# A change to a kernel

A Trainium2 kernel in raw Bass. Each change is traced through the code before it is run; then its result is given, and at the end why.

## The inputs

From the reference program:

~~~python
D_MODEL = 1024
BATCH = 1
SEQ = 256
DEPTH = 2
HEAD_DIM = 64
ATTN_WIDTH = D_MODEL // 2
N_Q_HEADS = ATTN_WIDTH // HEAD_DIM
N_KV_HEADS = 2
GQA_GROUP = N_Q_HEADS // N_KV_HEADS
KV_WIDTH = N_KV_HEADS * HEAD_DIM
WINDOW = 128
BLOCK = 128
N_BUCKETS = 32
MAX_DISTANCE = 128
SSM_GROUP_CH = 16
SSM_WIDTH = D_MODEL // 2
SSM_GROUPS = SSM_WIDTH // SSM_GROUP_CH
SSM_STATE = 64
DT_MIN = 1e-3
DT_MAX = 1e-1
N_BRANCHES = 2
IN_COLS = ATTN_WIDTH + 2 * KV_WIDTH + SSM_WIDTH + N_BRANCHES * D_MODEL
D_FF = 2816
N_EXPERTS = 8
TOP_K = 2
D_FF_EXPERT = 3584
N_DENSE = (DEPTH + 1) // 2
N_MOE = DEPTH // 2
PLE_DIM = 256
DEEPNORM_ALPHA = (2 * DEPTH) ** 0.25
DEEPNORM_BETA = (8 * DEPTH) ** -0.25
LN_EPS = 1e-5
NEG_INF = -1e30
kernel_name = "hybrid_swa_s5_moe_deepnorm"
~~~

The reference program's inputs, by name, type and shape:

~~~text
x: float32 [1, 256, 1024]
p: float32 [2, 1, 256, 256]
rel_bias: float32 [32, 8]
w_in: float32 [2, 1024, 3328]
attn_sinks: float32 [2, 8]
ssm_lambda_re: float32 [2, 32, 64]
ssm_lambda_im: float32 [2, 32, 64]
ssm_log_dt: float32 [2, 32]
ssm_b_re: float32 [2, 32, 64, 16]
ssm_b_im: float32 [2, 32, 64, 16]
ssm_c_re: float32 [2, 32, 16, 64]
ssm_c_im: float32 [2, 32, 16, 64]
ssm_d: float32 [2, 512]
w_glu: float32 [2, 512, 512]
b_glu: float32 [2, 512]
w_branch_attn: float32 [2, 512, 1024]
w_branch_ssm: float32 [2, 512, 1024]
w_out: float32 [2, 1024, 1024]
ln1_g: float32 [2, 1024]
ln1_b: float32 [2, 1024]
ffn_w_gate_up: float32 [1, 1024, 5632]
ffn_w_down: float32 [1, 2816, 1024]
moe_router: float32 [1, 1024, 8]
moe_w_gate_up: float32 [1, 8, 1024, 7168]
moe_w_down: float32 [1, 8, 3584, 1024]
ple_w_proj: float32 [2, 256, 1024]
ple_w_gate: float32 [2, 1024, 1024]
ln2_g: float32 [2, 1024]
ln2_b: float32 [2, 1024]
~~~

## The kernel

This version passes the check below. Parts that the changes do not touch are left out, as marked.

~~~python
from contextlib import ExitStack
import numpy as np
import concourse.bass as bass
from concourse import mybir
F32 = mybir.dt.float32
F32R = mybir.dt.float32r
I32 = mybir.dt.int32
U32 = mybir.dt.uint32
ALU = mybir.AluOpType
ACT = mybir.ActivationFunctionType
AX = mybir.AxisListType.X
P = 128
D = 1024
SEQ = 256
DEPTH = 2
KD = D // P
NB = SEQ // P
HEADS, HD, BUCKETS = 8, 64, 32
AW = 512
KA = AW // P
SG, SCH, SST = 32, 16, 64
CL = 4
NC = SEQ // CL
ST = SG * SST // P
DFF, DFE, NE, PLE = 2816, 3584, 8, 256
ALPHA = (2 * DEPTH) ** 0.25
EPS = 1e-5
NEG = -1e30
UNIT = 2048
RING = 6
SPLIT = 3
# ... lines 32 to 38 stand in the diff
FREED_BY = {22: 18, 23: 19, 24: 20, 25: 20, 26: 21, 27: 21}
DENSE_UNITS = 27
FFN_UNITS = 3 * FSTEPS
EXPERT_UNITS = 6 * ESTEPS
MOE_BASE = 2 * DENSE_UNITS + FFN_UNITS
SHORT_LAPS = ((0, 3), (23, 26))
LAYER_UNITS = DENSE_UNITS + FFN_UNITS
GEMM_GROUPS = 24
UNIT_OF_GROUP = {0: 0, 1: 1, 2: 2, 3: 3, 4: 4, 6: 5, 7: 6, 8: 7, 9: 8, 10: 9, 11: 10, 12: 11, 14: 12, 15: 13, 19: 15, 23: 17}
PLACE_IN_FULL = {5: 1, 13: 2, 16: 3, 17: 4, 18: 5, 20: 6, 21: 7, 22: 8}
LATE_HI = {12: "ring4", 13: "ring5", 14: "late", 15: "ring4", 16: "ring5", 17: "norm", 18: "ring4", 19: "late", 20: "ring5", 21: "ring4"}
EARLY_HI = {i: ("ring4", "ring5", "early")[i % 3] for i in range(11)} | {11: "turns"}
ROUNDS = ((0, range(8)), (1, range(4)), (1, range(4, 8)))
HI_PLACE = ({i: p for i, p in (EARLY_HI | LATE_HI).items() if i >= FIRST_SPLIT}, EARLY_HI | LATE_HI)
EARLY = 4
WARM = 6
GELU_C = 0.7978845608028654
BIAS_W = 3 * P
def constants():
    import math
    c = np.zeros((P, 4 * P + 8), np.float32)
    c[:, 0:P] = np.eye(P)
    c[:, P:2 * P] = np.arange(P)[None, :]
    c[:, 2 * P:3 * P] = np.arange(P)[:, None] < np.arange(P)[None, :]
    c[:, 3 * P:4 * P] = 1.0
    c[:, 4 * P:] = np.arange(8)[None, :]
    hot = np.zeros((BUCKETS + 1, BIAS_W), np.float32)
    for m in range(BIAS_W):
        dist = 2 * P - 1 - m
        if not 0 <= dist < P:
            hot[BUCKETS, m] = NEG
            continue
        half = BUCKETS // 2
        large = half + int(np.float32(np.log(np.float32(max(dist, 1)) / np.float32(half)))
                           / np.float32(math.log(128 / half)) * np.float32(BUCKETS - half))
        hot[dist if dist < half else min(large, BUCKETS - 1), m] = 1.0
    return c, hot
def program(nc, x, xT_in, pT_in, relb, hot_in, const_in, angles, bc_in,
            prep, w_in, w_glu, w_ba, w_bs, w_out, ln_in, w_gu, w_dn, router, moe_gu, moe_dn,
            w_pp, w_pg, bias_scratch, out):
    ctx = ExitStack()
    with ctx:
        BASE, END = 16512, 229344
        top = [0]
        def place(name, shape, dt=F32, at=None):
            n = int(np.prod(shape[1:]))
            if at is None:
                at = top[0]
                top[0] += -(-n // 8) * 8
                assert BASE + 4 * top[0] <= END, (name, top[0])
            return nc.alloc_sbuf_tensor_at(name, shape, dt, offset=BASE + 4 * at)
        def sem(name):
            return ctx.enter_context(nc.semaphore(name))
        ring = place("ring", [P, RING, UNIT])
        ringr = place("ring_split", [P, RING, UNIT], F32R, at=0)
        xa_at = top[0]
        xa = place("xa", [P, NB, D])
        xb_at = top[0]
        xb = place("xb", [P, NB, D])
        xbl = place("xbl", [P, NB, D], F32R, at=xb_at)
        lnp_at = top[0]
        lnp = place("lnp", [P, 2, D])
        cst = place("cst", [P, 4 * P + 8])
        small = place("small", [P, 48, 32])
        pT_at = top[0]
        pT = place("pT", [P, 2, SEQ])
        posm, comb = (place(n, [P, NB, 2 * NE + 8], at=pT_at + SEQ + i * 64) for i, n in enumerate(("posm", "comb")))
        xT_at = top[0]
        xT = place("xT", [P, KD, SEQ])
        rth, rtl = place("rth", [P, KD, 8], F32R), place("rtl", [P, KD, 8], F32R)
        npass = place("npass", [1, 8], I32)
        bias_at = top[0]
        bias = place("bias", [P, HEADS, SEQ])
        arena_at = top[0]
        ARENA = (END - BASE) // 4 - arena_at
        arena = place("arena", [P, ARENA // 8 * 8])
        GIN_AT, PROD_AT, CPOW_AT, SHIFTED_AT, TURNS_AT, RAW_AT = 7936, 12544, 16640, 20736, 24832, 26880
        LATE_AT = SHIFTED_AT
        xTh = place("xTh", [P, KD, SEQ], F32R, at=xT_at)
        xbh = place("xbh", [P, NB, D], F32R, at=lnp_at)
# ... lines 119 to 247 left out
        hi_ready, lo_ready = sem("unit_hi_ready"), sem("unit_lo_ready")
# ... lines 249 to 253 left out
        x0_hi, x0_lo = sem("input_hi_ready"), sem("input_lo_ready")
# ... lines 255 to 338 left out
        def is_split(l, i):
            return l == 1 or i >= FIRST_SPLIT
        def split_index(u):
            return u - PLAIN_UNITS
        def split_used(eng, u, laps=0):
            eng.wait_ge(unit_used, u + 1 + laps)
        def slot_free(eng, u):
# ... lines 346 to 352 left out
            elif i >= MIXER_UNITS:
                if l:
                    eng.wait_ge(lo_ready, split_index(u - RING) + 1)
# ... lines 356 to 391 left out
        def make_lo(eng, u, laps=0):
            eng.wait_ge(hi_ready, split_index(u) + 1 + laps * RING)
            hi, lo = parts(u)
            eng.tensor_tensor(lo, ring[:, ring_slot(u), :], hi.bitcast(F32), ALU.subtract).then_inc(lo_ready, 1)
# ... lines 396 to 512 left out
        def _(sp):
# ... lines 514 to 520 left out
            def load(u, src, slot):
                if not isinstance(u, int):
                    if in_moe[0]:
                        sp.wait_ge(lo_ready, u - RING + 1 - PLAIN_UNITS)
# ... lines 525 to 613 left out
        def _(pe):
# ... lines 615 to 683 left out
            for l in range(DEPTH):
# ... lines 685 to 689 left out
                def project(kind):
                    u, g = state["u"], state["g"]
                    split = is_split(*of_layer(u))
                    if split:
                        if l == 0:
                            pe.wait_ge(x0_lo, 1)
                        pe.wait_ge(lo_ready, split_index(u) + 1)
# ... lines 697 to 821 left out
                pe.wait_ge(lo_ready, split_index(u) + 1)
# ... lines 823 to 835 left out
                def branch(b, c, n):
                    v = u + 2 * (c // 4) + n
                    hi, lo = ((aTh, aTl), (gsh, gsl))[n]
                    if c % 4 == 0:
                        pe.wait_ge(lo_ready, split_index(v) + 1)
# ... lines 841 to 863 left out
                def by_token_halves(u, n, banks, hi, lo, before={}, first_block=None):
                    for i in range(n):
                        pe.wait_ge(lo_ready, split_index(u + i) + 1)
# ... lines 867 to 876 left out
                for i in range(4):
                    pe.wait_ge(lo_ready, split_index(u + i) + 1)
# ... lines 879 to 936 left out
                if l == 0:
                    def up(s, lap, par, free):
                        if free is not None:
                            pe.wait_ge(h_ready, free)
                        for o in range(2):
                            pe.wait_ge(lo_ready, split_index(s + o) + 1 + lap)
# ... lines 943 to 947 left out
                    def down(s, lap, par, ready, first=False, last=False):
                        pe.wait_ge(h_ready, ready)
                        pe.wait_ge(lo_ready, split_index(s) + 1 + lap)
# ... lines 951 to 987 left out
            def project(c, o, u, it, mid=None):
                n, w = units_of("g", c), 1 if c == CHUNKS - 1 else 2
                rows_ = KD // n
                for i in range(n):
                    if i == n // 2 and mid is not None:
                        mid()
                    pe.wait_ge(lo_ready, split_index(u + i) + 1 + it * EXPERT_UNITS)
# ... lines 995 to 1014 left out
            def down(i, u, it, mid=None):
# ... lines 1016 to 1018 left out
                for kk in range(2):
                    if kk and mid is not None:
                        mid()
                    pe.wait_ge(lo_ready, split_index(u) + 1 + it * EXPERT_UNITS)
# ... lines 1023 to 1337 left out
            def hidden_hi(i, y, e, p):
                act.activation(hidh[:, i % 2, :], slot_group(y, e, p)[:, :], ACT.Copy).then_inc(hT_ready, 1)
            def middle(it, e, p):
                lap = it * EXPERT_UNITS
                some_hi("g", 1, 2, 4, it), hidden_hi(0, 3, e, p), some_hi("d", 0, 0, 2, it)
                hidden_tanh(1, it, order[("g", 1)], lap)
                some_hi("u", 1, 0, 2, it)
                turned = slot_group(4, e, p)[:, 0:2 * P].rearrange("p (a b) -> p a b", a=2)
                act.activation(slotw[:], turned, ACT.Identity, accum_out=slot_gate).then_inc(spread_ready, 1)
                act.activation(spread[:], turned, ACT.Sign).then_inc(spread_ready, 1)
                act.wait_ge(spread_ready, 2 * it + 2)
                act.nop().then_inc(x_free[1], 1)
                some_hi("u", 1, 2, 4, it), hidden_hi(1, 5, e, p), some_hi("d", 1, 0, 2, it)
                some_hi("g", 2, 0, 4, it), hidden_hi(2, 6, e, p), some_hi("d", 2, 0, 2, it)
                hidden_tanh(2, it, order[("g", 2)], lap)
                some_hi("u", 2, 0, 4, it), hidden_hi(3, 7, e, p), some_hi("d", 3, 0, 2, it)
                some_hi("g", 3, 0, 2, it), some_hi("d", 4, 0, 1, it), hidden_hi(4, 8, e, p), some_hi("d", 4, 1, 2, it)
                hidden_tanh(3, it, order[("g", 3)], lap)
                some_hi("u", 3, 0, 2, it), some_hi("d", 5, 0, 1, it), hidden_hi(5, 9, e, p), some_hi("d", 5, 1, 2, it)
                make_hi(act, AHEAD_BASE, it * (EXPERT_UNITS // RING))
            def ending(e, p, second, last=False):
                lap = e * EXPERT_UNITS
                if last:
                    hidden_hi(ESTEPS - 1, 0, e, p)
                    some_hi("d", ESTEPS - 1, 1, 2, e, order_last)
                    ends = order_last
                else:
                    rows_hi(e, p, second)
                    some_hi("g", 0, 1, 4, e, order_ahead), hidden_hi(ESTEPS - 1, 0, e, p)
                    some_hi("d", ESTEPS - 1, 0, 2, e, order_ahead)
                    hidden_tanh(0, e + 1, order_ahead[("g", 0)], lap)
                    some_hi("u", 0, 0, 2, e, order_ahead)
                    ends = order_ahead
                for o in range(2):
                    if o == 0:
                        act.wait_ge(left_full, e + 1)
                    else:
                        split_used(act, ends[("d", ESTEPS - 1)] + 1, lap)
                    act.activation(yeh[:, o * 512:(o + 1) * 512], bank[2 + o][:, :], ACT.Copy, scale=slot_gate).then_inc(ye_hi, 1)
                if not last:
                    some_hi("u", 0, 2, 4, e, order_ahead), some_hi("g", 1, 0, 2, e + 1)
            some_hi("u", 0, 0, 2, 0, order_first)
            hidden_tanh(0, 0, order_first[("g", 0)], 0)
            some_hi("u", 0, 2, 4, 0, order_first), some_hi("g", 1, 0, 2, 0)
            middle(0, -1, 0)
            ending(0, 0, 1)
            middle(1, 0, 0)
            act.wait_ge(pass_ready, 1)
            pairs = act.value_load(npass[0:1, 0:1], min_val=NE // 2 - 1, max_val=NE - 1)
            with act.Fori(0, pairs) as pair:
                stage(pair + 1)
                with act.Fori(0, 2) as h:
                    e = 2 * pair + h + 1
                    ending(e, pair + 1, h)
                    middle(e + 1, e, pair + 1)
            ending(2 * pairs + 1, pairs, 0, True)
        @block.gpsimd
        def _(pool):
            c = Chain(pool, pool_step)
            pool.memset(zero, 0.0).then_inc(zero_ready, 1)
            c.link(pool.memset(half_neg, -0.5))
            def load_ln(n):
                if n:
                    pool.wait_ge(ln_used, 2 * n)
                pool.dma_start(lnp[:], ln_in[n]).then_inc(ln_dma, 16)
            def fill(*views):
                for v in views:
                    ins = pool.memset(v, 0.0)
                ins.then_inc(zeroed, 1)
            def zero_maps(l):
                fill(bpow.rearrange("p r a k c -> p (r a k c)"))
                fill(cpow.rearrange("p r a t c -> p (r a t c)"), c0[l].rearrange("p r a c -> p (r a c)"))
            def root(n):
                for b in range(NB):
                    pool.wait_ge(var_ready, NB * n + b + 1)
                    pool.tensor_tensor(norm_rstd[b], norm_veps[b], half_neg, ALU.pow).then_inc(rstd_ready, 1)
            fill(c0[0].rearrange("p r a c -> p (r a c)"))
            fill(cpow.rearrange("p r a t c -> p (r a t c)"))
            pool.wait_ge(zeroed, 2)
            pool.dma_start(pT[:], pT_in[0].rearrange("(k p) n -> p k n", p=P)).then_inc(pt_dma, 16)
            pool.wait_ge(decay_arg, 1)
            exp_accurate(pool, c.link, sm(RR), sm(RR), sm(NR), sm(NI), sm(DEN)).then_inc(decay_ready, 1)
            pool.wait_ge(decay_ready, 1)
            for l in range(DEPTH):
                for g in range(2) if l else ():
                    pool.wait_ge(u_ready, 2 * l + g + 1)
                    pool.wait_ge(zeroed, 3)
                    shift_inputs(pool.tensor_copy, g, (2, 3), shifted_ready[1])
                split_used(pool, l * LAYER_UNITS + 17)
                load_ln(2 * l)
                pool.wait_ge(pT_lo, l + 1)
                if l == 0:
                    root(0)
                    load_ln(1)
                    split_used(pool, MIXER_UNITS)
                    fill(shifted.rearrange("p a n -> p (a n)"))
                    pool.dma_start(pT[:], pT_in[1].rearrange("(k p) n -> p k n", p=P)).then_inc(pt_dma, 16)
                    pool.wait_ge(res_ready, 1)
                    zero_maps(1)
                    pool.wait_ge(zeroed, 5)
                    pool.wait_ge(raw_dma, 32)
                    temps = [xb[:, 0, 256 * i:256 * i + 256] for i in range(4)]
                    wide = (xb[:, 0, 0:512], xb[:, 0, 512:1024])
                    input_powers(pool, c.link, 1, wide, 8)
                    output_maps(pool, c.link, 1, temps)
                    output_powers(pool, c.link, 1, wide, 8, (0, 8))
                    pool.wait_ge(turns_used, 1)
                    make_turns(pool, c.link, temps[0:2], 1)
                    pool.nop().then_inc(turns_ready, 1)
                    root(1)
                else:
                    pool.dma_start(rt, router.rearrange("(k p) n -> p k n", p=P)).then_inc(rt_dma, 16)
                    root(2)
            pool.wait_ge(pass_ready, 1)
            pool.wait_ge(rows_done, 1)
            load_ln(3)
            for b in range(NB):
                pool.wait_ge(var_ready, 3 * NB + b + 1)
                pool.tensor_tensor(norm_rstd[b], norm_veps[b], half_neg, ALU.pow).then_inc(rstd_ready, 1)
        @block.vector
        def _(dve):
            c = Chain(dve, dve_step)
            link = c.link
            dve.wait_ge(angle_dma, 16)
            link(exp_accurate(dve, link, sm(DT), sm(LDT), sm(NR), sm(NI), sm(DEN)))
            dve.tensor_tensor(sm(RR), sm(LRE), sm(DT), ALU.mult).then_inc(decay_arg, 1)
            link(dve.tensor_tensor(sm(TH), sm(LIM), sm(DT), ALU.mult))
            link(dve.tensor_scalar(sm(K1), sm(TH), 0.15915494309189535, 12582912.0, ALU.mult, ALU.add))
            link(dve.tensor_scalar(sm(K1), sm(K1), -12582912.0, None, ALU.add))
            for part in (6.28125, 1.9340515136718750e-3, 1.2556659146e-06):
                link(dve.scalar_tensor_tensor(out=sm(TH), in0=sm(K1), scalar=-part, in1=sm(TH), op0=ALU.mult, op1=ALU.add))
            dve.tensor_scalar(sm(TH), sm(TH), -3.1415925, 3.1415925, ALU.max, ALU.min).then_inc(exp_in, 1)
            dve.wait_ge(exp_out, 2)
            link(dve.tensor_tensor(sm(CS), sm(SH), sm(SH), ALU.mult))
            link(dve.tensor_scalar(sm(CS), sm(CS), -2.0, 1.0, ALU.mult, ALU.add))
            dve.tensor_copy(sm(PWR), sm(CS))
            link(dve.tensor_copy(sm(PWI), sm(SN)))
            for j in range(7):
                a, b = sm(PWR + j), sm(PWI + j)
                dve.tensor_tensor(sm(K1), a, a, ALU.mult)
                dve.tensor_tensor(sm(K2), b, b, ALU.mult)
                link(dve.tensor_tensor(sm(PWI + j + 1), a, b, ALU.mult))
                dve.tensor_tensor(sm(PWR + j + 1), sm(K1), sm(K2), ALU.subtract)
                link(dve.tensor_scalar(sm(PWI + j + 1), sm(PWI + j + 1), 2.0, None, ALU.mult))
            dve.nop().then_inc(powers_ready, 1)
            dve.wait_ge(decay_ready, 1)
            link(dve.tensor_tensor(sm(R2), sm(RR), sm(RR), ALU.mult))
            dve.tensor_tensor(sm(LAR), sm(RR), sm(CS), ALU.mult)
            dve.tensor_tensor(sm(LAI), sm(RR), sm(SN), ALU.mult)
            dve.tensor_tensor(sm(LAR + 1), sm(R2), sm(PWR + 1), ALU.mult)
            dve.tensor_tensor(sm(LAI + 1), sm(R2), sm(PWI + 1), ALU.mult)
            link(dve.tensor_tensor(sm(RHO), sm(R2), sm(R2), ALU.mult))
            dve.tensor_tensor(sm(LAR + 3), sm(RHO), sm(PWR + 2), ALU.mult)
            dve.tensor_tensor(sm(LAI + 3), sm(RHO), sm(PWI + 2), ALU.mult)
            dve.tensor_tensor(sm(LAR + 2), sm(LAR + 1), sm(LAR), ALU.mult)
            dve.tensor_tensor(sm(LAI + 2), sm(LAR + 1), sm(LAI), ALU.mult)
            dve.tensor_tensor(sm(NR), sm(LAI + 1), sm(LAI), ALU.mult)
            link(dve.tensor_tensor(sm(NI), sm(LAI + 1), sm(LAR), ALU.mult))
            dve.tensor_tensor(sm(LAR + 2), sm(LAR + 2), sm(NR), ALU.subtract)
            link(dve.tensor_tensor(sm(LAI + 2), sm(LAI + 2), sm(NI), ALU.add))
            scratch_a, scratch_b = xb[:, 1, :], lg.rearrange("p a b -> p (a b)")
            dve.wait_ge(raw_dma, 16)
            dve.wait_ge(in_map_zeroed, 2)
            input_powers(dve, link, 0, (scratch_a, scratch_b), ST)
            link(dve.tensor_tensor(sm(NR), sm(RR), sm(CS), ALU.mult))
            link(dve.tensor_scalar(sm(NR), sm(NR), -1.0, None, ALU.add))
# ... lines 1504 to 1587 left out
            for l in range(DEPTH):
                G = l * GEMM_GROUPS
                def early_lo(i):
                    if is_split(l, i):
                        make_lo(dve, l * LAYER_UNITS + i)
# ... lines 1593 to 1622 left out
                        early_lo(between)
                    dve.tensor_tensor(prod[:, 0, :], vw[:, 2, :], co, ALU.mult)
                    dve.tensor_tensor(prod[:, 1, :], vw[:, 3, :], si, ALU.mult)
                    dve.tensor_tensor(prod[:, 2, :], vw[:, 2, :], si, ALU.mult)
                    link(dve.tensor_tensor(prod[:, 3, :], vw[:, 3, :], co, ALU.mult))
                    dve.tensor_tensor(xs[b][:, 0, :], prod[:, 0, :], prod[:, 1, :], ALU.subtract)
                    dve.tensor_tensor(xs[b][:, 1, :], prod[:, 2, :], prod[:, 3, :], ALU.add).then_inc(xs_ready, 1)
                    dve.wait_ge(xs_ready, n + 1)
                    if n == 1:
                        dve.nop().then_inc(turns_used, 1)
                def logits(r):
                    n, hs = ROUNDS[r]
                    w, o = len(hs), (1 - n) * P
                    dve.wait_ge(sc_full, 3 * l + r + 1)
                    if l == 0 and r == 0:
                        dve.wait_ge(bias_dma, 16)
                    if 3 * l + r >= 1:
                        dve.wait_ge(pt_full, 3 * l + r)
                    rows_ = lg8 if n == 0 else lg
                    for j in range(2):
                        src = bank[5 + j][:, :].rearrange("p (a n) -> p a n", a=4) if n == 0 else halves(5 + j)
                        ins = dve.tensor_tensor(rows_[:, j:w:2, :], src, bias[:, hs[0] + j:hs[0] + w:2, o:], ALU.add)
                    link(ins)
                    link(dve.tensor_reduce(mx[:, 0:w], rows_, AX, ALU.max))
                    sk = sink[:, 8 * l + hs[0]:8 * l + hs[0] + w]
                    link(dve.tensor_tensor(mx[:, 0:w], mx[:, 0:w], sk, ALU.max))
                    dve.tensor_tensor(esk[:, 0:w], sk, mx[:, 0:w], ALU.subtract).then_inc(soft_in, 1)
                    dve.tensor_scalar(neg_mx[:, 0:w], mx[:, 0:w], -1.0, None, ALU.mult).then_inc(soft_in, 1)
                def normalise(r):
                    n, hs = ROUNDS[r]
                    w = len(hs)
                    rows_ = lg8 if n == 0 else lg
                    dve.wait_ge(soft_exp, 2 * (3 * l + r + 1))
                    link(dve.tensor_tensor(den[:, 0:w], den[:, 0:w], esk[:, 0:w], ALU.add))
                    link(dve.reciprocal(den[:, 0:w], den[:, 0:w]))
                    dve.tensor_tensor(rows_, rows_, den[:, 0:w].unsqueeze(2).to_broadcast([P, w, rows_.shape[2]]),
                                      ALU.mult).then_inc(probs, 1)
                def skip_terms(b):
                    dve.wait_ge(y_full, 2 * l + b + 1)
                    for cc in range(2):
                        ch = 2 * b + cc
                        ins = dve.scalar_tensor_tensor(out=yT[:, ch, :], in0=uT[:, ch, :], scalar=sm_d[:, 4 * l + ch:4 * l + ch + 1],
                                                       in1=bank[4 if b == 0 else 2][:, cc * SEQ:(cc + 1) * SEQ], op0=ALU.mult, op1=ALU.add)
                    link(ins)
                def attended_lo(r):
                    n, hs = ROUNDS[r]
                    c, w = hs[0] // 2, len(hs) // 2
                    dve.wait_ge(a_ready, 3 * l + r + 1)
                    part = (slice(None), slice(c, c + w), slice(n * P, (n + 1) * P))
                    dve.tensor_tensor(aTl[part], bank[7][:, 0:w * P].rearrange("p (c n) -> p c n", c=w), aTh[part].bitcast(F32),
                                      ALU.subtract).then_inc(a_lo, 1)
                def gelu_in_half(b):
                    skip_terms(b)
                    y, a = yT[:, 2 * b:2 * b + 2, :], ga[:, 2 * b:2 * b + 2, :]
                    link(dve.tensor_tensor(a, y, y, ALU.mult))
                    link(dve.tensor_scalar(a, a, 0.044715, 1.0, ALU.mult, ALU.add))
                    dve.tensor_tensor(a, a, y, ALU.mult).then_inc(gelu_in, 1)
                def gelu_half(b):
                    y, a = yT[:, 2 * b:2 * b + 2, :], ga[:, 2 * b:2 * b + 2, :]
                    dve.wait_ge(gelu_th, 2 * l + b + 1)
                    dve.scalar_tensor_tensor(out=a, in0=a, scalar=1.0, in1=y, op0=ALU.add, op1=ALU.mult).then_inc(gelu_ready, 1)
                def gelu_lo(b):
                    dve.wait_ge(ga_hi, 2 * l + b + 1)
                    dve.scalar_tensor_tensor(out=gsl[:, 2 * b:2 * b + 2, :], in0=ga[:, 2 * b:2 * b + 2, :], scalar=0.5,
                                             in1=gsh[:, 2 * b:2 * b + 2, :].bitcast(F32), op0=ALU.mult, op1=ALU.subtract).then_inc(ga_lo, 1)
                def gated(b):
                    dve.wait_ge(glu_th, 4 * l + 2 * b + 2)
                    dve.scalar_tensor_tensor(out=sT[:, 2 * b:2 * b + 2, :], in0=uT[:, 2 * b:2 * b + 2, :], scalar=1.0,
                                             in1=ga[:, 2 * b:2 * b + 2, :], op0=ALU.add, op1=ALU.mult).then_inc(s_ready, 1)
                def gated_lo(b):
                    dve.wait_ge(s_hi, 2 * l + b + 1)
                    dve.scalar_tensor_tensor(out=gsl[:, 2 * b:2 * b + 2, :], in0=sT[:, 2 * b:2 * b + 2, :], scalar=0.25,
                                             in1=gsh[:, 2 * b:2 * b + 2, :].bitcast(F32), op0=ALU.mult, op1=ALU.subtract).then_inc(s_lo, 1)
                if l == 0:
                    temps = (prod[:, 0, :], prod[:, 1, :])
                    output_powers(dve, link, 0, (scratch_a[:, 0:512], scratch_b[:, 0:512]), 8, (0,))
                    dve.wait_ge(x0_hi, 1)
                    dve.tensor_tensor(xIl[:], xT[:], x0h[:].bitcast(F32), ALU.subtract).then_inc(x0_lo, 1)
                    scan_states(0), logits(0)
                    normalise(0), scan_states(1)
                    output_powers(dve, link, 0, temps, 8, (8,))
                else:
                    scan_states(0), early_lo(5), logits(0), early_lo(6), normalise(0), early_lo(7), scan_states(1, 8)
                attended_lo(0), early_lo(9), logits(1), gelu_in_half(0), normalise(1), early_lo(10)
                dve.wait_ge(gelu_in, 2 * l + 1)
                gelu_half(0), gelu_in_half(1), early_lo(11)
                dve.wait_ge(gelu_in, 2 * l + 2)
                gelu_half(1), early_lo(12)
                dve.wait_ge(gelu_ready, 2 * (l + 1))
                gelu_lo(0), gelu_lo(1), attended_lo(1), logits(2), early_lo(13), normalise(2)
                if l == 1:
                    early_lo(14), gated(0), gated(1), early_lo(15)
                else:
                    gated(0), gated(1), early_lo(14)
                dve.wait_ge(s_ready, 2 * (l + 1))
                gated_lo(0), gated_lo(1)
                if l == 0:
                    early_lo(15)
                attended_lo(2), early_lo(16)
                def merged_lo(k):
                    dve.wait_ge(m_hi, KD * l + k + 1)
                    dve.tensor_tensor(mTl[:, k, :], mtmp[:, k % 2, 2, :], mTh[:, k, :].bitcast(F32), ALU.subtract).then_inc(m_lo, 1)
                for k in range(KD):
                    g = 16 + k
                    group_full(dve, l, g)
                    a, m = bank[g % 2], mtmp[:, k % 2]
                    link(dve.scalar_tensor_tensor(out=m[:, 0, :], in0=gth[:, k, :], scalar=1.0, in1=a[:, 0:SEQ],
                                                  op0=ALU.add, op1=ALU.mult))
                    link(dve.scalar_tensor_tensor(out=m[:, 1, :], in0=gth[:, KD + k, :], scalar=1.0, in1=a[:, SEQ:2 * SEQ],
                                                  op0=ALU.add, op1=ALU.mult))
                    dve.nop().then_inc(g_free[g % 2], 1)
                    dve.tensor_tensor(m[:, 2, :], m[:, 0, :], m[:, 1, :], ALU.add).then_inc(m_ready, 1)
                    if k:
                        merged_lo(k - 1)
                    if k == 1:
                        early_lo(17)
                    if k == 5:
                        early_lo(18)
                merged_lo(KD - 1)
                early_lo(19), early_lo(20), early_lo(21)
                if l == 0:
                    dve.wait_ge(x_dma, 16)
                link(dve.tensor_scalar(xa[:], xa[:], ALPHA, None, ALU.mult))
                U = l * LAYER_UNITS + MIXER_UNITS
                dve.wait_ge(pT_hi, l + 1)
                dve.tensor_tensor(pTl[:], pT[:], pTh[:].bitcast(F32), ALU.subtract).then_inc(pT_lo, 1)
                split_used(dve, U - 3)
                make_lo(dve, U), make_lo(dve, U + 1)
                def mixed(b):
                    if b == 0:
                        dve.wait_ge(o_full, 2 * l + 1)
                    else:
                        split_used(dve, U - 1)
                    for o in range(2):
                        part = xa[:, b, o * 512:(o + 1) * 512]
                        link(dve.scalar_tensor_tensor(out=part, in0=bank[OUT_BANKS[2 * b + o]][:, :], scalar=0.5, in1=part,
                                                      op0=ALU.mult, op1=ALU.add))
                layer_norm(2 * l, mixed, xa, xb)
                for i in range(4):
                    if l == 1 and i == 2:
                        dve.wait_ge(rt_hi, 1)
                        dve.tensor_tensor(rtl[:], rt, rth[:].bitcast(F32), ALU.subtract).then_inc(rt_lo, 1)
                    dve.wait_ge(xT_hi, 4 * l + i + 1)
                    b, q = i // 2, i % 2
                    part = (slice(None), slice(4 * q, 4 * q + 4), slice(b * P, (b + 1) * P))
                    dve.tensor_tensor(xTl[part], bank[OUT_BANKS[i]][:, :].rearrange("p (k n) -> p k n", k=4), xTh[part].bitcast(F32),
                                      ALU.subtract).then_inc(xT_lo, 1)
                make_lo(dve, U + 2), make_lo(dve, U + 3)
                if l == 0:
                    make_lo(dve, U + 4), make_lo(dve, U + 5), make_lo(dve, U + 6)
                    for b in (1, 0):
                        gated_input(0, b), add_residual(b)
                    dve.nop().then_inc(res_ready, 1)
                else:
                    route()
                    make_lo(dve, U + 4)
                    assign_slots()
                    first_picks()
                    make_lo(dve, U + 5)
                    for q in range(4):
                        dve.wait_ge(first_hi, q + 1)
                        dve.wait_ge(staged, q + 1)
                        dve.tensor_tensor(xgl[:, 2 * q:2 * q + 2, :], halves(GATHER_BANKS[q])[:, :, 0:P], xgh[:, 2 * q:2 * q + 2, :].bitcast(F32),
                                          ALU.subtract).then_inc(first_lo, 1)
                    make_lo(dve, U + 6)
                def hidden(i, par):
# ... lines 1789 to 1797 left out
                if l == 0:
                    V = U + 7
                    make_lo(dve, V), hidden(1, 0), make_lo(dve, V + 1), hidden_lo(1, 0), make_lo(dve, V + 2)
                    make_lo(dve, V + 3), hidden(2, 1), make_lo(dve, V + 4), hidden_lo(2, 1), make_lo(dve, V + 5)
                    V += 6
                    n0 = c.n
                    with dve.Fori(1, FSTEPS // 2) as m:
                        c.base, laps = (m - 1) * 2, m - 1
                        for t in range(2):
                            make_lo(dve, V + 3 * t, laps)
                            hidden(2 * m + 1 + t, t)
                            make_lo(dve, V + 3 * t + 1, laps)
                            hidden_lo(2 * m + 1 + t, t)
                            make_lo(dve, V + 3 * t + 2, laps)
                    c.base, c.n = 0, n0 + 2 * (FSTEPS // 2 - 1)
                    V += 6 * (FSTEPS // 2 - 1)
                    make_lo(dve, V), hidden(FSTEPS, 0), hidden_lo(FSTEPS, 0)
                    make_lo(dve, LAYER_UNITS)
# ... lines 1816 to 1830 left out
            def some_lo(kind, c, n0, n1, it, where=None):
                u = (order if where is None else where)[(kind, c)]
                for n in range(n0, n1):
                    make_lo(dve, u + n, it * (EXPERT_UNITS // RING))
# ... lines 1835 to 1865 left out
            def middle(it, second):
# ... lines 1867 to 1882 left out
                make_lo(dve, AHEAD_BASE, it * (EXPERT_UNITS // RING))
# ... lines 1884 to 1919 left out
            make_lo(dve, MOE_BASE + 2), make_lo(dve, MOE_BASE + 3)
# ... lines 1921 to 2025 left out
~~~

## The check

Each version is built for the chip and then run in the instruction-level simulator with its race detector on. The run must end, and the outputs must be finite and agree with the reference within bounds. A version can fail by a data race, a semaphore race, a deadlock, NaN or inf, wrong values, a read of memory that it has not written, or a refusal by the build. The simulator fills memory that was never written with NaN and refuses most reads of bytes that still belong to an earlier tile.

## Change 1, to the kernel above

~~~diff
--- before.py
+++ after.py
@@ -32,7 +32,7 @@
 FSTEPS = DFF // 256
 ESTEPS = DFE // 512
 MIXER_UNITS = 22
-FIRST_SPLIT = 9
+FIRST_SPLIT = 7
 PLAIN_UNITS = FIRST_SPLIT
 MIXER_RING = 4
 RING_ORDER = (2, 3, 0, 5, 1, 4)
~~~

### Trace

1. The diff has one hunk: `FIRST_SPLIT` goes from 9 to 7.
   - `PLAIN_UNITS = FIRST_SPLIT` becomes 7, so `split_index(u) = u - PLAIN_UNITS` rises by 2 for every unit.
   - `is_split(0, i)` becomes true for i = 7 and 8.
   - `HI_PLACE[0]` gains entries 7 and 8.
   - The semaphores whose counts change are `hi_ready` and `lo_ready`. Buffers touched are the ring slots and the hi places of units 7 and 8. No shape changes.

2. New hi places. `EARLY_HI` gives `("ring4", "ring5", "early")[i % 3]`. For 7, 7 % 3 = 1, so "ring5". For 8, 8 % 3 = 2, so "early". Units 9, 10 and 11 keep "ring4", "ring5" and "turns". Unit 10 now follows unit 7 in ring5 within layer 0. The code that turns these names into addresses and waits for their release is left out. Whether "early" is idle in layer 0 cannot be settled from the printed lines.

3. The PE consumer. `project` computes `split = is_split(*of_layer(u))`. If true, it waits `x0_lo` >= 1 and then `lo_ready` >= `split_index(u) + 1`. For u = 7 that is 1, for u = 8 it is 2, and for u = 9 it is 3, where it was 1 before. Group 8 uses unit 7 and group 9 uses unit 8 by `UNIT_OF_GROUP`, so both waits are new in layer 0.

4. Could `x0_lo` be the blocker? The vector stream increments it right after `dve.wait_ge(x0_hi, 1)`, before `scan_states(0)` and `logits(0)`. The printed order puts nothing from attention in front of it, so this operand is available without unit 7.

5. Who makes the low parts of units 7 and 8 in layer 0? `lo_ready` rises by one per `make_lo`. For a mixer unit of layer 0 this comes through `early_lo(i)`, guarded by `is_split`. Under `if l == 0:` the calls are `scan_states(0), logits(0)` and `normalise(0), scan_states(1)`, beside two of `output_powers` and the making of `xIl`. None of them makes the low part of 7 or 8. `early_lo(7)` and `scan_states(1, 8)`, whose second argument appears to feed `early_lo(between)`, stand only in the `else:` branch. The first common call is `early_lo(9)`. Lines 1504 to 1587 and 1593 to 1622 are left out. A call for 7 there shared by both layers would repeat the printed layer 1 call, and every later count would then be one too high.

6. Counts by hand in layer 0, from the printed calls. `early_lo(9)` waits `hi_ready` >= 3, which the two extra high parts can supply if the scalar engine follows `HI_PLACE`. It then raises `lo_ready` to 1, not 3. Units 10, 11 and 12 leave it at 2, 3 and 4, while PE expects 4, 5 and 6 for them. The deficit stays at two. At the last mixer unit, 21, the vector side has made 13 and PE wants 15.

7. Can PE at least reach the first increment? `early_lo(9)` follows `attended_lo(0)`, which waits `a_ready` >= 1. That needs the first attention product, which needs `normalise(0)`. In layer 1 the low parts of 7 and 8 are made before `attended_lo(0)`, which suggests PE consumes them before finishing round 0. If layer 0 has the same PE order, PE stops at unit 7 on `lo_ready` >= 1, while the vector engine stops on `a_ready` >= 1. The PE round order is in omitted lines, so this exact meeting point is probable rather than proved.

8. The other order: suppose PE finishes round 0 first. Then the increment from unit 9 admits unit 7, whose low part nobody made, so its values would be bad. Later, unit 9 needs count 3, so PE waits for unit 11's increment. Does slack of two rescue it to the end? After `early_lo(16)` the vector engine enters the merge loop with 8 made. `group_full` for k = 0 needs PE group 16. The low parts of units 19 to 21 come after that loop. By `early_lo(21)` only 13 exist, and next `split_used(dve, U - 3)` waits for `unit_used` >= 20, that is, for unit 19. Unit 19 needs 13, which is met. `make_lo(dve, U)` and `make_lo(dve, U + 1)` then give 15, so this point may pass. The deficit persists through every later wait.

9. The end of the deficit: the loops have the same number of `make_lo` calls as before, while every PE target, `split_index(...) + 1 + lap`, is two higher. The last PE target cannot be met by the printed producers. A stop is therefore certain somewhere. The SP reload waits on `lo_ready` are raised by two in the same way.

10. Weighing. The missing low parts of units 7 and 8 are the decisive fault, and the circular wait at the first attention round is the likeliest place to meet it. A race on "early" or ring5, or on the unmade low part, is possible but depends on omitted lines. The forecast is a deadlock between PE on `lo_ready` and the vector engine on PE's attention result.

Verdict before the run: it deadlocks (chance of passing: 5 in 100).

### Result

The version deadlocked.

~~~text
DeadlockException: Deadlock detected!
simulate(): machine quiescent with 8 timeline(s) still parked — deadlock:
  Core 0: DVE waits for ACT, ACT waits for PE, PE waits for DVE.
  The program has branches, so an instruction said to be still to come may never run.
  Core 0: DVE is stuck at I-8725 (TensorTensor, kernel.py:1672): a_ready (Sem195) is 0 and must be >= 1. ACT I-6740 (Activation, kernel.py:1153) would add 1, but comes 3 instructions after I-6735, where ACT is stuck; 5 more instructions would add to it.
  Core 0: ACT is stuck at I-6735 (Activation, kernel.py:1130): unit_used (Sem106) is 7 and must be >= 8. PE I-1230 (Matmult, kernel.py:628) would add 1, but comes 48 instructions after I-1182, where PE is stuck; 187 more instructions would add to it.
  Core 0: PE is stuck at I-1182 (EventSemaphore, just before kernel.py:626): unit_lo_ready (Sem119) is 0 and must be >= 1. DVE I-8727 (TensorTensor, kernel.py:395) would add 1, but comes 1 instruction after I-8725, where DVE is stuck; 185 more instructions would add to it.
  Core 0: SP is stuck at I-142 (DMACopy, kernel.py:530): unit_used (Sem106) is 7 and must be >= 8. PE I-1230 (Matmult, kernel.py:628) would add 1, but comes 48 instructions after I-1182, where PE is stuck; 187 more instructions would add to it.
  Core 0: PL is stuck at I-8129 (DMACopy, kernel.py:1402): unit_used (Sem106) is 7 and must be >= 18. PE I-1230 (Matmult, kernel.py:628) would add 1, but comes 48 instructions after I-1182, where PE is stuck; 187 more instructi
~~~

## Trying a fix

Steps 5 and 7 found it: PE waits at I-1182 for `unit_lo_ready` 1, while DVE I-8725 waits for `a_ready`; ACT I-6735 closes the circle on `unit_used` 8. Layer 0 needs `early_lo(7)` and `early_lo(8)` before `attended_lo(0)`, at a point the vector engine demonstrably reached.

~~~diff
--- before.py
+++ after.py
@@ -1702,4 +1702,5 @@
                     normalise(0), scan_states(1)
                     output_powers(dve, link, 0, temps, 8, (8,))
+                    early_lo(7), early_lo(8)
                 else:
                     scan_states(0), early_lo(5), logits(0), early_lo(6), normalise(0), early_lo(7), scan_states(1, 8)
~~~

The two calls raise `lo_ready` to 2 before unit 9 adds its own count, so all 15 mixer increments exist in layer 0. The high parts of 7 and 8 likely come before scalar's wait for `unit_used` 8. The main risk is the place "early", newly used in layer 0: its address is left out and a race there could have been hidden. Chance of passing: 66 in 100.

The patched version passed the check.

The run confirms both points: the two calls supply the missing counts in unit order, and "early" brings no reported fault. It was not run on a chip. This cures the fault and keeps the change; the two calls bring with them the waits on `hi_ready` that `make_lo` contains. "`early_lo(8)` before `attended_lo(0)`": the message proves that place only for unit 7. Layer 1's places, after `normalise(0)` and apparently in `scan_states(1, 8)`, are an untested alternative. That the high parts come before that wait was a guess at left-out lines.

## Why change 1 failed

The deciding rule comes from code and message: each wait target needs enough increments that do not themselves depend on that wait. Before the change `is_split` was false for units 7 and 8 in layer 0, so PE needed no low part of them. The Trainium skill's "Debugging Trainium Hangs" lists unsatisfiable waits as a hang cause, so a chip would hang too (not run).

The trace in hindsight. The forecast was right, by the true cause. Step 5 found the missing producers and step 7 the meeting point, with both engines and both thresholds of 1 as reported. Recounted, step 8's 13 made and step 6's 15 wanted at unit 21 hold.

Step 10's "the vector engine on PE's attention result" misses a link: ACT would raise `a_ready`, and ACT itself waits on unit_used >= 8. Step 8 assumes that unit 9's increment follows once PE finishes round 0 first. ACT's own wait stands before the instruction that raises `a_ready`, so that increment would not come in that order either. Step 8's "this point may pass" also leaves the merge loop unchecked: unit 15 would need 9 with 8 made before `early_lo(17)`, so that order would stop there at the latest.

Steps 2, 7 and 8 leaned on left-out lines. The result does not settle PE's order in step 7, because ACT stops on unit_used first. The patched version shows that the "early" and ring5 places raise no fault in the check once the low parts are made.

To carry over. When a constant turns more units into split ones, list for each new unit and each layer the call that makes its low part, and check that this call does not stand behind a result whose engines are waiting for that same unit.
